# A change to a kernel

A Trainium2 kernel in Tile for eight cores. Each change is traced through the code before it is run; then its result is given, and at the end why.

## The inputs

From the reference program:

~~~python
D_MODEL = 1024
BATCH = 1
SEQ = 512
DEPTH = 1
CHUNK = 64
POOL_WINDOWS = (2, 4, 8, 16)
POOL_GROUPS = len(POOL_WINDOWS)
D_POOL = D_MODEL // 2
POOL_GC = D_POOL // POOL_GROUPS
RWKV_HEAD = 64
D_RWKV = D_MODEL
RWKV_HEADS = D_RWKV // RWKV_HEAD
D_DECAY_LORA = 64
D_AAA_LORA = 64
D_GATE_LORA = 160
D_FF = 4 * D_MODEL
N_BRANCH = 2
D_SHIFTED = 3 * D_RWKV + D_DECAY_LORA + D_AAA_LORA + D_GATE_LORA
D_IN = D_POOL + D_SHIFTED + N_BRANCH * D_MODEL
SHIFT_SPLITS = (D_RWKV, 2 * D_RWKV, 3 * D_RWKV, 3 * D_RWKV + D_DECAY_LORA,
                3 * D_RWKV + D_DECAY_LORA + D_AAA_LORA)
ALPHA = (2 * DEPTH) ** 0.25
BETA = (8 * DEPTH) ** -0.25
LN_EPS = 1e-5
GN_EPS = 64e-5
kernel_name = "hybrid_pool_rwkv7_adaln_deepnorm"
_drawn_inputs = setup_float32
def setup_float32(seed: int = 0) -> dict:
    key = jax.random.key(0)
    ks = jax.random.split(key, 28)
    L = DEPTH
    def nrm(k, shape, scale):
        return jax.random.normal(k, shape, jnp.float32) * scale
    return {
        "x": nrm(ks[0], (BATCH, SEQ, D_MODEL), 1.0),
        "c": nrm(ks[1], (BATCH, D_MODEL), 1.0),
        "w_ada": nrm(ks[2], (L, D_MODEL, 6 * D_MODEL), 0.5 * D_MODEL ** -0.5),
        "b_ada": nrm(ks[3], (L, 6 * D_MODEL), 0.02),
        "w_in": nrm(ks[4], (L, D_MODEL, D_IN), D_MODEL ** -0.5),
        "mu_shift": jax.random.uniform(ks[5], (L, D_SHIFTED), jnp.float32),
        "pool_mix": nrm(ks[6], (L, POOL_GROUPS, POOL_GC, POOL_GC), POOL_GC ** -0.5),
        "pool_scale": 1.0 + nrm(ks[7], (L, D_POOL), 0.1),
        "w_pool_up": nrm(ks[8], (L, D_POOL, D_MODEL), D_POOL ** -0.5),
        "w0": jax.random.uniform(ks[9], (L, D_RWKV), jnp.float32, -4.0, 1.0),
        "w_decay_up": nrm(ks[10], (L, D_DECAY_LORA, D_RWKV), 0.5 * D_DECAY_LORA ** -0.5),
        "a0": nrm(ks[11], (L, D_RWKV), 0.5),
        "w_aaa_up": nrm(ks[12], (L, D_AAA_LORA, D_RWKV), 0.5 * D_AAA_LORA ** -0.5),
        "w_gate_up": nrm(ks[13], (L, D_GATE_LORA, D_RWKV), D_GATE_LORA ** -0.5),
        "k_k": 0.85 + nrm(ks[14], (L, D_RWKV), 0.05),
        "k_a": 1.0 + nrm(ks[15], (L, D_RWKV), 0.05),
        "r_k": nrm(ks[16], (L, RWKV_HEADS, RWKV_HEAD), 0.1),
        "gn_g": 1.0 + nrm(ks[17], (L, D_RWKV), 0.05),
        "gn_b": nrm(ks[18], (L, D_RWKV), 0.02),
        "w_rwkv_up": nrm(ks[19], (L, D_RWKV, D_MODEL), D_RWKV ** -0.5),
        "w_out": nrm(ks[20], (L, D_MODEL, D_MODEL), BETA * D_MODEL ** -0.5),
        "ln1_g": 1.0 + nrm(ks[21], (L, D_MODEL), 0.05),
        "ln1_b": nrm(ks[22], (L, D_MODEL), 0.02),
        "w_ff1": nrm(ks[23], (L, D_MODEL, D_FF), D_MODEL ** -0.5),
        "w_ff2": nrm(ks[24], (L, D_FF, D_MODEL), BETA * D_FF ** -0.5),
        "ln2_g": 1.0 + nrm(ks[25], (L, D_MODEL), 0.05),
        "ln2_b": nrm(ks[26], (L, D_MODEL), 0.02),
    }
def setup_float32(seed=0):
    import zlib
    import numpy as np
    out = dict(_drawn_inputs(seed))
    spreads = {}
    factors = {'w_decay_up': 5.059,
     'k_k': 8.0,
     'k_a': 5.424,
     'gn_g': 7.825,
     'gn_b': 28.394,
     'ln1_b': 2.713,
     'ln2_b': 2.806,
     'pool_scale': 3.348}
    for name, (base, spread) in spreads.items():
        noise = np.random.default_rng([zlib.crc32(name.encode()), seed]).standard_normal(out[name].shape)
        drawn = base * np.exp(spread * noise) if base else spread * noise
        out[name] = __import__('jax').numpy.asarray(drawn.astype(out[name].dtype))
    for name, factor in factors.items():
        out[name] = (out[name] * factor).astype(out[name].dtype)
    return out
def setup_inputs():
    return {k: jnp.asarray(v).astype(jnp.bfloat16) for k, v in setup_float32(0).items()}
~~~

## The kernel

This version passes the check below. Parts that the changes do not touch are left out, as marked.

~~~python
import math
import numpy as np
import concourse.bass as bass
import concourse.tile as tile
from concourse import mybir
from concourse.libnrt import PhysicalAddress, logical_to_physical_core_id
from concourse.kernels.custom_comms.operand import get_peer_info
AF = mybir.ActivationFunctionType
ALU = mybir.AluOpType
BF = mybir.dt.bfloat16
F32 = mybir.dt.float32
AX = ("core_a", "core_b", "hbm")
GROUPS = [list(range(8))]
ALPHA = 2.0 ** 0.25
LN_EPS = 1e-5
GN_EPS = 64e-5
E05 = math.exp(-0.5)
NBIAS = 8
def input_shard_spec():
    return {
        "c": (None, AX),
        "w_ada": (None, AX, None),
        "w0": (None, AX), "a0": (None, AX), "k_k": (None, AX), "k_a": (None, AX),
        "r_k": (None, AX, None), "gn_g": (None, AX), "gn_b": (None, AX),
        "w_decay_up": (None, None, AX), "w_aaa_up": (None, None, AX), "w_gate_up": (None, None, AX),
        "w_ff1": (None, None, AX), "w_ff2": (None, AX, None),
    }
# ... lines 28 to 50 left out
    def __init__(self, t, q):
        self.t, self.q = t, q
    def __getitem__(self, parts):
        return self.t[parts, self.q, :]
class _Ordered:
    def __init__(self, tc, eng):
        self.tc, self.eng, self.on, self.last = tc, eng, False, None
    def __getattr__(self, name):
        f = getattr(self.eng, name)
        def call(*a, **k):
            r = f(*a, **k)
            if self.on and hasattr(r, "ins"):
                if self.last is not None:
                    self.tc.add_manual_dep(r.ins, self.last.ins.name, mybir.DependencyInfo(mybir.DependencyClass.NoSync, mybir.DependencyReason.DATA), reason="issue order")
                self.last = r
            return r
        return call
def kernel(tc, ins, outs):
# ... lines 69 to 86 left out
    SY = nc.sync
    V, S_, T_, P_ = (_Ordered(tc, e) for e in (nc.vector, nc.scalar, nc.tensor, nc.gpsimd))
    def ordered(on):
        for e in (V, S_, T_):
            e.on = on
    from contextlib import ExitStack
    with tc.sbuf_pool(name="keep", bufs=1) as keep, tc.psum_pool(name="ps", bufs=1) as pp:
# ... lines 94 to 96 left out
        def sb(shape, dt=BF, tag=None, bufs=1):
            cnt[0] += 1
            if tag:
                return cur[0].tile(shape, dt, name=f"t{cnt[0]}", tag=tag, bufs=bufs)
            return cur[0].tile(shape, dt, name=f"t{cnt[0]}")
        def kp(shape, dt=BF):
            cnt[0] += 1
            return keep.tile(shape, dt, name=f"k{cnt[0]}")
        def ps(shape, dt=F32):
            cnt[0] += 1
            return pp.tile(shape, dt, name=f"p{cnt[0]}", tag="ps", bufs=8)
        def const(val):
            t = kp([128, 1], F32)
            P_.memset(t[:], val)
            return t
        pid_s = SY.partition_id()
        pid_a = nc.scalar.partition_id()
        def after(d, *gates):
            for g in gates:
                if g is not None:
                    tc.add_manual_dep(d.ins, g.ins.name, mybir.DependencyInfo(mybir.DependencyClass.Sync, mybir.DependencyReason.DATA), reason="load order")
            return d
# ... lines 119 to 145 left out
        wkvr = sb([128, 3, 8, 128], tag="wp1")
        wk, wv, wr = (wkvr[:, i] for i in range(3))
        wda = sb([128, 128])
        NCB = 512 + 8 * 64 + 128
# ... lines 150 to 161 left out
        def loads1(gate):
            def ld(**kw):
                return after(SY.dma_start(**kw), gate)
            ld(out=wlo[:, 5:8, 0:288], in_=lo_src[:, 5:8])
            ld(out=wk, in_=dcols(512 + 1024))
        def loads1b(gate):
            def ld(**kw):
                return after(SY.dma_start(**kw), gate)
            ld(out=wda[0:64, :], in_=ins["w_decay_up"][0])
            ld(out=wda[64:128, :], in_=ins["w_aaa_up"][0])
            ld(out=cb[:, 0:128], in_=t_cb[:, 0:128])
        def loads2(gate):
            hist = [None, None, None]
            def ld(**kw):
                d = after(SY.dma_start(**kw), gate, hist[-3])
                hist.append(d)
            def small(**kw):
                after(SY.dma_start(**kw), gate)
# ... lines 180 to 182 left out
            small(out=wg[0:32, 1, :], in_=ins["w_gate_up"][0][128:160])
            ld(out=wr, in_=dcols(512))
            ld(out=wgt[:, 0], in_=dcols(3872))
            small(out=win_[:].rearrange("p a b c -> p (a b c)"), in_=t_win[bass.ds(pid_s * 80, 80), :])
# ... lines 187 to 209 left out
        def gather(dst, src, pattern, rearr=False):
            with tc.collective(replica_groups=GROUPS, shared_outs=[dst], sems=1) as cc:
                (r,) = cc.sems
                if rearr:
                    inc = cc.remote_dma_broadcast_einops(dst, src, remote_sem=r, rearrange=pattern)
                else:
                    inc = cc.remote_dma_broadcast_einops(dst, src, remote_sem=r, repeat=pattern)
                cc.wait_inc(r, inc, acquire=[dst])
        S_.preload_act_table_set("sigmoid_and_others")
# ... lines 219 to 228 left out
        def modpart(wcol, n):
            p = ps([128, 512])
            for j in range(n):
                T_.matmul(p[:, j:j + 1], lhsT=wcol(j), rhs=cond[:], start=True, stop=True)
            part = sb([128, n], F32)
            loads1(V.tensor_copy(part[:], p[:, 0:n]))
            allp = sb([128, 8, n], F32)
            gather(allp[:], part[:], "R p f -> S p R f")
            return allp
        def modsum(allp, n):
            tot = sb([128, n], F32)
            V.tensor_reduce(out=tot[:], in_=allp[:].rearrange("p r j -> p j r"), axis=mybir.AxisListType.X, op=ALU.add)
            return tot
# ... lines 242 to 244 left out
        BY_ACT = (3, 6, 7)
        BY_DVE = (0, 1, 2, 4, 5)
# ... lines 247 to 273 left out
        def own(b, act):
            if act:
                return S_.activation(hmod[:, b, :], pxo(b), AF.Identity, bias=sh1[:, b:b + 1], scale=sc1[:, b:b + 1])
            else:
                V.tensor_scalar(out=hmod[:, b, :], in0=pxo(b), scalar1=sc1[:, b:b + 1], scalar2=sh1[:, b:b + 1], op0=ALU.mult, op1=ALU.add)
# ... lines 279 to 281 left out
        loa12 = sb([128, 8, 2, 64])
        front = tc.collective(replica_groups=GROUPS, shared_outs=[hTh[0][:], hTh[1][:], loa0[:], loa12[:]], sems=4)
        cc = front.__enter__()
        incs = [cc.remote_dma_broadcast_einops(hTh[i][:].rearrange("p r k t -> p r (k t)"), hmod[:, i * 4:i * 4 + 4, :].rearrange("p k t -> p (k t)"),
                                               remote_sem=cc.sems[i], repeat="R p f -> S p R f") for i in range(2)]
        cc.wait_inc(cc.sems[0], incs[0], acquire=[hTh[0][:]])
        V.tensor_tensor(out=hh[:], in0=pxh[:], in1=bc16(sc1[:]), op=ALU.mult)
        S_.copy(hown[:, :, 16:80], hmod[:])
# ... lines 290 to 294 left out
        def xo_evac():
            S_.activation(xo[:, 0:3], pxoh[0][:, 0:3], AF.Copy, scale=ALPHA)
            S_.activation(xo[:, 4:6], pxoh[0][:, 3:5], AF.Copy, scale=ALPHA)
            S_.activation(xo[:, 3:4], pxoh[1][:, 0:1], AF.Copy, scale=ALPHA)
            S_.activation(xo[:, 6:8], pxoh[1][:, 1:3], AF.Copy, scale=ALPHA)
# ... lines 300 to 322 left out
        V.tensor_tensor(out=kk2[:], in0=col(5), in1=col(5), op=ALU.mult)
        inc = cc.remote_dma_broadcast_einops(loa0[:], lo0[:], remote_sem=cc.sems[2], repeat="R p f -> S p R f")
        cc.wait_inc(cc.sems[1], incs[1], acquire=[hTh[1][:]])
        hist, ld = loads2(g_lo)
        cc.wait_inc(cc.sems[2], inc, acquire=[loa0[:]])
        inc2 = cc.remote_dma_broadcast_einops(loa12[:].rearrange("p r m t -> p r (m t)"), lo12[:].rearrange("p a b -> p (a b)"), remote_sem=cc.sems[3], repeat="R p f -> S p R f")
        cc.wait_inc(cc.sems[3], inc2, acquire=[loa12[:]])
        front.__exit__(None, None, None)
        HF = (0, 1)
        smask = sb([128, 4, 64], F32)
        P_.memset(smask[:], 1.0)
        P_.memset(smask[:, :, 0:1], 0.0)
        def proj(w, hf, ks=range(8), p=None):
            p = ps([128, 256]) if p is None else p
            for k in ks:
                T_.matmul(p[:], lhsT=w[:, k, :], rhs=hTh[k // 4][:, hf * 4:hf * 4 + 4, k % 4, :], start=k == 0, stop=k == 7)
            return p
        flp = lambda t: t.rearrange("p a b -> p (a b)")
        fl = lambda t: t[:].rearrange("p a b -> p (a b)")
        half = lambda dt=BF, tag=None: sb([128, 4, 64], dt, tag=tag)
        hsl = lambda hf: slice(hf * 256, hf * 256 + 256)
        VEC = lambda n, dt=BF, tag=None: [[half(dt, tag and f"{tag}{i}{f}") for f in HF] for i in range(n)]
        tA, tB = sb([128, 513], F32), sb([128, 513], F32)
        for t in (tA, tB):
            P_.memset(t[:, 0:1], 0.0)
        def shift_s(p, t, i, hf):
            S_.activation(t[:, 1 + 256 * hf:257 + 256 * hf], p[:], AF.Copy, scale=col(i))
        def shift_all(p, t, i):
            S_.activation(t[:, 1:513], p[:], AF.Copy, scale=col(i))
        def shift_v(p, t, i, hf, o):
            V.scalar_tensor_tensor(out=fl(o), in0=p, scalar=omu[:, i:i + 1], in1=t[:, hsl(hf)], op0=ALU.mult, op1=ALU.add)
        ksq, kk, km, rinv, rim = VEC(5, tag="sv")
        k0, v0, r0, sa, k2, E3, kkn, at, bn, bt, kt, rt, bp, kq, dP = VEC(15)
        sgz, L = VEC(2, F32)
        E1 = [sb([128, 4, 65]) for _ in HF]
# ... lines 358 to 364 left out
        mm = sb([128, 4, 64])
        sigq = []
        def gates_gen():
            for s in range(2):
                for hf in HF:
                    p = ps([128, 256])
                    for i in range(4):
                        proj(wgt[:, s], hf, range(2 * i, 2 * i + 2), p)
                        if i < 3:
                            yield
                    def ev(p=p, s=s, hf=hf):
                        x = sb([128, 256], F32, tag="gx", bufs=4)
                        V.tensor_scalar(out=x[:], in0=p[:], scalar1=-80.0, scalar2=None, op0=ALU.max)
                        sigq.append(lambda: S_.activation(x[:], x[:], AF.Exp, scale=-1.0))
                        sigq.append(lambda: S_.activation(x[:], x[:], AF.Ln, bias=c_one[:]))
                        sigq.append(lambda: S_.activation(gsd[:, hf * 4:hf * 4 + 4, s, :], x[:].rearrange("p (a b) -> p a b", b=64), AF.Exp, scale=-1.0))
                    yield ev
        gates = gates_gen()
        def sig(n=1):
            for _ in range(n):
                if sigq:
                    sigq.pop(0)()
        def fill_gates(n=1, hold=False):
            for _ in range(n):
                ev = next(gates, None)
                if ev and not hold:
                    ev()
            return ev
        def prod(hf, n):
            if n == 1:
                V.scalar_tensor_tensor(out=fl(kkn[hf]), in0=fl(rinv[hf]), scalar=1e12, in1=fl(kk[hf]), op0=ALU.min, op1=ALU.mult)
            elif n == 2:
                V.tensor_tensor(out=fl(bn[hf]), in0=fl(kkn[hf]), in1=fl(sa[hf]), op=ALU.mult)
            elif n == 3:
                V.tensor_tensor(out=bt[hf][:], in0=bn[hf][:], in1=E3[hf][:], op=ALU.mult)
            else:
                V.tensor_tensor(out=at[hf][:], in0=kkn[hf][:], in1=E1[hf][:, :, 0:64], op=ALU.mult)
        gs = sb([128, 512])
        def gate(pg, f):
            T_.matmul(pg[:, hsl(f)], lhsT=wg[:, 0, :], rhs=loa12[:, f * 4:f * 4 + 4, 0, :], start=True, stop=False)
            T_.matmul(pg[:, hsl(f)], lhsT=wg[0:32, 1, :], rhs=loa12[0:32, f * 4:f * 4 + 4, 1, :], start=False, stop=True)
        pk = [proj(wk, hf, range(4)) for hf in HF]
        pz = [ps([128, 256]) for _ in HF]
        pa = [ps([128, 256]) for _ in HF]
# ... lines 409 to 412 left out
        for hf in HF:
            proj(wk, hf, range(4, 8), pk[hf])
        for hf in HF:
            S_.activation(fl(sgz[hf]), pz[hf][:], AF.Sigmoid, bias=col(3))
        for hf in HF:
            S_.activation(fl(sa[hf]), pa[hf][:], AF.Sigmoid, bias=col(4))
            if hf == 0:
                shift_s(pk[1], tA, 1, 1)
        S_.preload_act_table_set("natural_log_exp_and_others")
        pn = [ps([128, 256]) for _ in HF]
        V.tensor_scalar(out=tA[:, 1:257], in0=pk[0][:], scalar1=col(1), scalar2=None, op0=ALU.mult)
        for hf in HF:
            shift_v(pk[hf][:], tA, 1, hf, k0[hf])
        for hf in HF:
            V.scalar_tensor_tensor(out=fl(ksq[hf]), in0=fl(k0[hf]), scalar=kk2[:], in1=fl(k0[hf]), op0=ALU.mult, op1=ALU.mult)
        for hf in HF:
            V.tensor_tensor_scan(out=fl(L[hf]), data0=fl(smask), data1=fl(sgz[hf]), initial=0.0, op0=ALU.mult, op1=ALU.add)
        pv, pr = ps([128, 512]), ps([128, 512])
        proj(wv, 0, p=pv[:, hsl(0)])
        for hf in HF:
            T_.matmul(pn[hf][:], lhsT=ones_h, rhs=fl(ksq[hf]), start=True, stop=True)
        proj(wv, 1, p=pv[:, hsl(1)])
        for hf in HF:
            P_.tensor_scalar(out=fl(kk[hf]), in0=fl(k0[hf]), scalar1=col(5), scalar2=None, op0=ALU.mult)
# ... lines 437 to 440 left out
        for f in HF:
            gate(pg, f)
        proj(wr, 0, p=pr[:, hsl(0)])
        lnn = [sb([128, 256], F32, tag="sh", bufs=3) for _ in HF]
        def a_ln(hf):
            S_.activation(lnn[hf][:], pn[hf][:], AF.Ln, bias=c_nb[:], scale=2.0 ** 30)
        def a_rinv(hf):
            S_.activation(fl(rinv[hf]), lnn[hf][:], AF.Exp, bias=c_15[:], scale=-0.5)
        def a_e1(hf):
            return S_.activation(E1[hf][:, :, 1:65], L[hf][:], AF.Exp, scale=-E05)
        def a_e3(hf):
            S_.activation(fl(E3[hf]), fl(L[hf]), AF.Exp, scale=E05)
# ... lines 453 to 459 left out
        a_e3(1)
        shift_all(pv, tB, 2)
        for n in (1, 2, 4, 3):
            prod(0, n)
# ... lines 464 to 477 left out
            yield
            p = ps([128, 4, 64])
            for g in range(4):
                for i in range(2):
                    T_.matmul(p[:, g, :], lhsT=u[:, g * 128:(g + 1) * 128], rhs=win_[:, i, g, :], start=i == 0, stop=i == 1)
            V.tensor_copy(mm[:], p[:])
            yield
        filler = fill_gen()
        def fill(n=1):
            for _ in range(n):
                next(filler, None)
        def big(w, nm):
            for h in range(4):
                ld(out=w[:, h * 2:h * 2 + 2], in_=ins[nm][0][h * 256:(h + 1) * 256].rearrange("(k p) c -> p k c", p=128))
        big(wru, "w_rwkv_up")
        big(wout, "w_out")
        HS = (slice(0, 64), slice(64, 128))
        def hps(dt=F32):
            return ps([128, 4, 64], dt)
        def pairs(hf, terms, dt=F32, p=None):
            p = hps(dt) if p is None else p
            for c in range(4):
                for h in range(2):
                    for i, (l, r) in enumerate(terms):
                        T_.matmul(p[HS[h], c, :], lhsT=l(h, c), rhs=r(h, c), start=i == 0, stop=i == len(terms) - 1)
            return p
        tm = lambda t: (lambda h, c: t[HS[h], c, :])
        idm = lambda h, c: ident[HS[h], HS[h]]
        def evac(p, eng, rot=True):
            o = sb([128, 4, 64], tag="ev", bufs=16) if rot else half()
            if eng is S_:
                S_.copy(o[:], p[:])
            else:
                V.tensor_copy(o[:], p[:])
            return o
        def trans(hf, src):
            p = hps(BF)
            for c in range(4):
                for h in range(2):
                    T_.transpose(p[HS[h], c, :], src[HS[h], c, :], ident[HS[h], HS[h]])
            return p
        Nn, NT, Gm, P4, ID8 = VEC(5, tag="sv")
        DT, D, E1T, E2T, FT, P2, X1, X2 = VEC(8)
        for f in HF:
            P_.memset(X1[f][:], 0.0)
            P_.memset(X2[f][:], 0.0)
        def vadd(o, p, other):
            V.tensor_tensor(out=o[:], in0=p[:], in1=other, op=ALU.add)
            return o
        def vmask(o, p, m):
            V.tensor_tensor(out=o[:], in0=p[:], in1=bc4(m), op=ALU.mult)
            return o
        def pl_(o, a, b, op=ALU.mult):
            P_.tensor_tensor(out=o[:], in0=a[:], in1=b, op=op)
        pc2 = kp([128, 64], F32)
        col2 = lambda i: pc2[:, i:i + 1]
        def params():
            ptr2 = ps([128, 128], BF)
            T_.transpose(ptr2[:], prow2[:], ident[:])
            S_.copy(pc2[:], ptr2[:, 0:64])
        gg = sb([128, 512])
        bv = [half(), half()]
        bb = [half(), half()]
        rkm = sb([128, 128])
        rk = [half(), half()]
        D2, D2T, D4, D4T, W1, U0, QT, vt, akT, att, akv, btt, ktt, rbT, rkT = ([None, None] for _ in range(15))
        part2 = sb([128, 32], F32)
        allp2 = kp([128, 8, 32], F32)
        def mod_part2():
            p = ps([128, 32])
            for j in range(32):
                T_.matmul(p[:, j:j + 1], lhsT=wada2[j // 16][:, j % 16 * 128:(j % 16 + 1) * 128], rhs=cond[:], start=True, stop=True)
                if j % 8 == 7:
                    if j == 31:
                        S_.copy(part2[:], p[:])
                    yield
        mp2 = mod_part2()
        def rmask(f):
            pm_ = ps([128, 2, 4, 64])
            p = [pairs(f, [(tm(t[f]), tm(rt[f]))], p=pm_[:, i]) for i, t in enumerate((bt, kt))]
            def masks(n):
                if n:
                    rkT[f] = vmask(half(), p[1], mUPI)
                else:
                    rbT[f] = vmask(half(), p[0], mUPN)
            return masks
        def qt(f):
            QT[f] = evac(pairs(f, [(idm, tm(rt[f])), (tm(W1[f]), tm(rbT[f]))]), S_, False)
        def bonus(f):
            pb = pbo[:, hsl(f)]
            T_.matmul(pb, lhsT=rkm[:], rhs=fl(rk[f]), start=True, stop=True)
            return lambda: V.tensor_tensor(out=fl(bv[f]), in0=pb, in1=fl(v0[f]), op=ALU.mult)
        def bias(f):
            t = half(F32)
            P_.tensor_scalar(out=fl(t), in0=fl(bv[f]), scalar1=col2(9), scalar2=None, op0=ALU.add)
            P_.tensor_tensor(out=fl(bb[f]), in0=fl(t), in1=gs[:, hsl(f)], op=ALU.mult)
        P_.on = True
        wpu = [sb([128, 2, 1024], tag="wp0"), sb([128, 2, 1024], tag="wa")]
        p1 = pairs(0, [(tm(bt[0]), tm(at[0]))])
        p2 = pairs(0, [(tm(at[0]), tm(bt[0]))])
        proj(wr, 1, range(4), pr[:, hsl(1)])
        for n in (1, 2, 4, 3):
            prod(1, n)
        vmask(DT[0], p1, mDT)
        vmask(D[0], p2, mD)
        abS_ = [evac(p1, S_)]
        S_.copy(gs[:], pg[:])
        p1 = pairs(1, [(tm(bt[1]), tm(at[1]))])
        p2 = pairs(1, [(tm(at[1]), tm(bt[1]))])
        vmask(DT[1], p1, mDT)
        abS_.append(evac(p1, S_))
        vmask(D[1], p2, mD)
        PTb = [E1[f][:, :, 64:65].to_broadcast([128, 4, 64]) for f in HF]
        PTn = sb([128, 8, 1])
        for hf in HF:
            S_.activation(PTn[:, hf * 4:hf * 4 + 4, :], E1[hf][:, :, 64:65], AF.Copy, scale=-1.0)
        for f in HF:
            pl_(kt[f], k2[f], E3[f][:])
        for f in HF:
            pl_(FT[f], DT[f], bc4(mID), ALU.add)
        for f in HF:
            pl_(E1T[f], abS_[f], bc4(mE1T))
        for f in HF:
            pl_(bp[f], bt[f], PTn[:, f * 4:f * 4 + 4, :].to_broadcast([128, 4, 64]))
        for f in HF:
            pl_(E2T[f], abS_[f], bc4(mE2T))
        for f in HF:
            pl_(kq[f], kt[f], PTb[f])
        for h in range(2):
            after(P_.dma_start(out=wpu[h][:], in_=ins["w_pool_up"][0][h * 256:(h + 1) * 256].rearrange("(k p) c -> p k c", p=128)), g_e1)
        shift_v(pv[:, hsl(0)], tB, 2, 0, v0[0])
        for f in HF:
            pA = pairs(f, [(tm(DT[f]), tm(D[f]))])
            pB = pairs(f, [(tm(D[f]), tm(DT[f]))])
            D2[f] = evac(pA, V)
            D2T[f] = evac(pB, S_)
        shift_v(pv[:, hsl(1)], tB, 2, 1, v0[1])
        proj(wr, 1, range(4, 8), pr[:, hsl(1)])
        shift_all(pr, tA, 0)
        fill_gates(2)
        for f in HF:
            pA = pairs(f, [(tm(D2T[f]), tm(D2[f]))])
            pB = pairs(f, [(tm(D2[f]), tm(D2T[f]))])
            pC = pairs(f, [(idm, tm(FT[f])), (tm(D2[f]), tm(FT[f]))])
            D4[f] = evac(pA, V)
            D4T[f] = evac(pB, S_)
            S_.copy(P2[f][:], pC[:])
        shift_v(pr[:, hsl(0)], tA, 0, 0, r0[0])
        fill_gates(2)
        for f in HF:
            pA = pairs(f, [(tm(D4T[f]), tm(D4[f]))])
            pB = pairs(f, [(idm, tm(P2[f])), (tm(D4[f]), tm(P2[f]))])
            vadd(ID8[f], pA, bc4(mID))
            S_.copy(P4[f][:], pB[:])
        shift_v(pr[:, hsl(1)], tA, 0, 1, r0[1])
        params()
        fill_gates(2)
        for f in HF:
            pA = pairs(f, [(tm(P4[f]), tm(ID8[f]))])
            pB = pairs(f, [(tm(ID8[f]), tm(P4[f]))])
            V.tensor_copy(Nn[f][:], pA[:])
            S_.copy(NT[f][:], pB[:])
        sig(2)
        for f in HF:
            pl_(rt[f], r0[f], E1[f][:, :, 1:65])
        for f in HF:
            pl_(rk[f], r0[f], k2[f][:])
        P_.tensor_scalar(out=rkm[:], in0=ones_h, scalar1=col2(7), scalar2=None, op0=ALU.mult)
        def cols(t, a):
            return lambda h, c: t[HS[h], c, :].rearrange("p (q b s) -> p q b s", q=2, b=2)[:, :, a, :]
        c4 = lambda t, a: t[:].rearrange("p c (q b s) -> p (c q) b s", q=2, b=2)[:, :, a, :]
        c4p = lambda t: t[:].rearrange("p c (q s) -> p (c q) s", q=2)
        def pairs32(hf, terms):
            p = ps([128, 4, 32])
            for c in range(4):
                for h in range(2):
                    for i, (l, r) in enumerate(terms):
                        T_.matmul(p[HS[h], c, :], lhsT=l(h, c), rhs=r(h, c), start=i == 0, stop=i == len(terms) - 1)
            return p
        for f in HF:
            pA = pairs32(f, [(tm(E1T[f]), cols(Nn[f], 0))])
            V.tensor_copy(c4(X1[f], 0), c4p(pA))
        akp = [pairs(f, [(tm(kt[f]), tm(at[f]))]) for f in HF]
        fill(1)
        akT[0] = vmask(half(), akp[0], mUP)
        for f in HF:
            pA = pairs32(f, [(tm(NT[f]), cols(X1[f], 0))])
            pB = pairs32(f, [(idm, cols(NT[f], 1)), (tm(X1[f]), cols(NT[f], 1))])
            V.tensor_tensor(out=c4(Nn[f], 0), in0=c4p(pA), in1=c4(Nn[f], 0), op=ALU.add)
            S_.copy(c4(NT[f], 1), c4p(pB))
        vtp = [pairs(f, [(tm(v0[f]), lambda h, c: cen[HS[h], HS[h]])]) for f in HF]
        for f in HF:
            vt[f] = evac(vtp[f], S_, False)
        akT[1] = vmask(half(), akp[1], mUP)
        fill_gates(2)
        fill(2)
        sig(2)
        for f in HF:
            pA = pairs32(f, [(tm(E2T[f]), lambda h, c, f=f: Nn[f][HS[h], c, 0:32])])
            V.tensor_copy(X2[f][:, :, 0:32], pA[:])
        pat = [trans(f, at[f]) for f in HF]
        fill(1)
        for f in HF:
            pA = pairs32(f, [(tm(X2[f]), lambda h, c, f=f: NT[f][HS[h], c, 32:64])])
            V.tensor_tensor(out=NT[f][:, :, 32:64], in0=pA[:], in1=NT[f][:, :, 32:64], op=ALU.add)
        for f in HF:
            att[f] = evac(pat[f], V, False)
        for f in HF:
            akv[f] = evac(pairs(f, [(tm(akT[f]), tm(vt[f]))]), S_, False)
        for f in HF:
            P_.tensor_tensor(out=dP[f][:], in0=bc4(mID), in1=PTb[f], op=ALU.mult)
        for f in HF:
            btt[f] = evac(trans(f, bp[f]), S_, False)
        fill_gates(4)
        fill(1)
        MT = NT
        for f in HF:
            pA = pairs(f, [(tm(MT[f]), tm(att[f]))])
            pB = pairs(f, [(tm(MT[f]), tm(akv[f]))])
            W1[f] = evac(pA, V, False)
            U0[f] = evac(pB, S_, False)
        for f in HF:
            ktt[f] = evac(trans(f, kq[f]), S_, False)
        V.tensor_scalar(out=gg[:], in0=gs[:], scalar1=col2(8), scalar2=None, op0=ALU.mult)
        of = kp([128, 8, 64])
        oa = kp([128, 8, 64])
        Sst = sb([128, 8, 64])
        Hs = []
        def gh(f):
            pA = pairs(f, [(tm(W1[f]), tm(btt[f]))])
            vadd(Gm[f], pA, dP[f][:])
            p = pairs(f, [(tm(btt[f]), tm(U0[f])), (tm(ktt[f]), tm(vt[f]))])
            Hs.append(half(F32))
            if f == 0:
                S_.copy(Sst[:, 1, :], p[:, 0, :])
            S_.copy(Hs[f][:], p[:])
        def gn_gen(lo, hi):
            n, f = (hi - lo), lo // 4
            q = slice(lo % 4, lo % 4 + n)
            pq_ = po_[lo // 2 - f][:]
            osq, rst, y1, y2 = (sb([128, n, 64])[:] for i in range(4))
            gsl = gg[:].rearrange("p (c t) -> p c t", t=64)[:, lo:hi, :]
            S_.square(osq, pq_)
            V.tensor_tensor(out=y1, in0=pq_, in1=gsl, op=ALU.mult)
            yield
            pvar = hps()[:, 0:n, :]
            T_.matmul(flp(pvar), lhsT=j64, rhs=flp(osq), start=True, stop=True)
            yield
            lnv = sb([128, 256], F32, tag="sh", bufs=3)[:, 0:n * 64]
            S_.activation(lnv, flp(pvar), AF.Ln, bias=c_gneps[:])
            yield
            S_.activation(flp(rst), lnv, AF.Exp, scale=-0.5)
            yield
            V.tensor_tensor(out=y2, in0=y1, in1=rst, op=ALU.mult)
            yield
            V.tensor_tensor(out=of[:, lo:hi, :], in0=y2, in1=bb[f][:, q, :], op=ALU.add)
            yield
        nx = lambda g: next(g, None)
        def step(c):
            e = c - 1
            if e:
                V.tensor_tensor(out=Sst[:, c, :], in0=pch[e % 2][:, e // 2, :], in1=Hs[e // 4][:, e % 4, :], op=ALU.add)
            if c < 7:
                for h in range(2):
                    T_.matmul(pch[c % 2][HS[h], c // 2, :], lhsT=Gm[c // 4][HS[h], c % 4, :], rhs=Sst[HS[h], c, :], start=True, stop=True)
        po = lambda c: _Row(po_[0], c) if c < 4 else _Row(po_[c // 2 - 1], c % 2)
        def out1(c):
            f, q = c // 4, c % 4
            for h in range(2):
                o = po(c)[HS[h]]
                T_.matmul(o, lhsT=U0[f][HS[h], q, :], rhs=rbT[f][HS[h], q, :], start=True, stop=False)
                T_.matmul(o, lhsT=vt[f][HS[h], q, :], rhs=rkT[f][HS[h], q, :], start=False, stop=c == 0)
        def out2(c):
            f, q = c // 4, c % 4
            for h in range(2):
                T_.matmul(po(c)[HS[h]], lhsT=Sst[HS[h], c, :], rhs=QT[f][HS[h], q, :], start=False, stop=True)
        gh(0)
        mid = tc.collective(replica_groups=GROUPS, shared_outs=[allp2[:], gal[:], oa[:]], sems=3)
        mc = mid.__enter__()
        pch = [ps([128, 4, 64]) for _ in range(2)]
        pbo = ps([128, 512])
        bo = [bonus(f) for f in HF]
        step(1)
        for f in HF:
            bo[f]()
            bias(f)
        gh(1)
        rm0 = rmask(0)
        po_ = [hps(), ps([128, 2, 64]), ps([128, 2, 64])]
        gn = [gn_gen(0, 4), gn_gen(4, 6), gn_gen(6, 8)]
        def warm(n, rhs):
            pw = ps([128, 512])
            for _ in range(n):
                T_.matmul(pw[:], lhsT=ident[:], rhs=rhs, start=True, stop=True)
        def pool_up():
            pyp = ps([128, 8, 64])
            for b in range(8):
                for g in range(4):
                    T_.matmul(pyp[:, b, :], lhsT=wpu[g // 2][:, g % 2, b * 128:(b + 1) * 128], rhs=mp[:, g, :], start=g == 0, stop=g == 3)
                yield pyp
        step(2)
        rm0(0)
        fill_gates(2)
        sig(2)
        step(3)
        gev = fill_gates(2, True)
        sig(2)
        step(4)
        gev()
        rm1 = rmask(1)
        step(5)
        sig(12)
        ginc = mc.remote_dma_broadcast_einops(gal[:], gsd[:].rearrange("p a s t -> p a (s t)"), remote_sem=mc.sems[0], rearrange="R p S f -> S p R f")
        qt(0)
        rm1(0)
        fill(1)
        step(6)
        rm0(1)
        qt(1)
        fill(2)
        out1(0)
        out1(1)
        out2(1)
        rm1(1)
        step(7)
        for c in (2, 3):
            out1(c)
            out2(c)
        nx(gn[0])
        fill(1)
        for c in (4, 5):
            out1(c)
            out2(c)
        nx(gn[1])
        for c in (6, 7):
            out1(c)
            out2(c)
        nx(gn[2])
        for g in (0, 1):
            nx(gn[g])
        fill(1)
        nx(gn[2])
        nx(gn[0])
        nx(gn[1])
        nx(gn[0])
        nx(gn[2])
        nx(gn[1])
        nx(gn[2])
        warm(1, wru[:, 0, 0:512])
        for _ in range(2):
            nx(mp2)
        pmx = hps()
        for g in range(4):
            T_.matmul(pmx[:, g, :], lhsT=pmix[:, g, :], rhs=mm[:, g, :], start=True, stop=True)
        nx(gn[0])
        mp = sb([128, 4, 64])
        V.tensor_tensor(out=mp[:], in0=pmx[:], in1=pc2[:, 13:17].unsqueeze(2).to_broadcast([128, 4, 64]), op=ALU.mult)
        nx(gn[0])
        for g in (1, 2, 1, 2):
            nx(gn[g])
        for _ in range(2):
            nx(mp2)
        warm(1, wru[:, 0, 0:512])
        pup = pool_up()
        for _ in range(8):
            pyp = next(pup)
        warm(2, wru[:, 0, 0:512])
        pinc = mc.remote_dma_broadcast_einops(allp2[:], part2[:], remote_sem=mc.sems[2], repeat="R p f -> S p R f")
        oinc = mc.remote_dma_broadcast_einops(oa[:], of[:], remote_sem=mc.sems[1], rearrange="R p S f -> S p R f")
        g_of = V.last
        for h in range(2):
            after(SY.dma_start(out=wf1[:, h * 4:h * 4 + 4], in_=ins["w_ff1"][0][h * 512:(h + 1) * 512].rearrange("(k p) c -> p k c", p=128)), g_of)
        mc.wait_inc(mc.sems[0], ginc, acquire=[gal[:]])
        mc.wait_inc(mc.sems[1], oinc, acquire=[oa[:]])
        mc.wait_inc(mc.sems[2], pinc, acquire=[allp2[:]])
        mid.__exit__(None, None, None)
        xo_evac()
        yp = kp([128, 8, 64])
        V.tensor_tensor(out=yp[:], in0=pyp[:], in1=sg[:, :, 0, :], op=ALU.mult)
        def scale1(lo, hi):
            for k in range(lo, hi):
                V.tensor_scalar(out=wf1[:, k, :], in0=wf1[:, k, :], scalar1=A2[:, k:k + 1], scalar2=None, op0=ALU.mult)
        stack.close()
        stack = ExitStack()
        cur[0] = stack.enter_context(tc.sbuf_pool(name="phase_b", bufs=1, reuse_waits="tile"))
        hl = lambda: [sb([128, 4, 64]) for _ in HF]
        b4 = lambda i: slice(i * 4, i * 4 + 4)
        parts = [(0, 4), (4, 6), (6, 8)]
        pyr = [ps([128, b - a, 64]) for a, b in parts]
        mi = [None] * 8
        for i, (lo, hi) in enumerate(parts):
            for b in range(lo, hi):
                for r in range(8):
                    T_.matmul(pyr[i][:, b - lo, :], lhsT=wru[:, r, b * 128:(b + 1) * 128], rhs=oa[:, r, :], start=r == 0, stop=r == 7)
            yr, m_ = sb([128, hi - lo, 64]), sb([128, hi - lo, 64])
            g_yr = V.tensor_tensor(out=yr[:], in0=pyr[i][:], in1=sg[:, lo:hi, 1, :], op=ALU.mult)
            V.tensor_tensor(out=m_[:], in0=yr[:], in1=yp[:, lo:hi, :], op=ALU.add)
            for b in range(lo, hi):
                mi[b] = m_[:, b - lo, :]
        for h in range(2):
            after(SY.dma_start(out=wf2[:, h * 2:h * 2 + 2], in_=ins["w_ff2"][0][h * 256:(h + 1) * 256].rearrange("(k p) c -> p k c", p=128)), g_yr)
        for i_, nm in ((0, "ln2_g"), (1, "ln2_b")):
            for h in range(2):
                after(SY.dma_start(out=g2b[h * 64:h * 64 + 64, i_, :], in_=ins[nm][:, h * 512:h * 512 + 512].to_broadcast([64, 512])), g_yr)
        gt1_ = sb([128, 8], F32)
        V.tensor_reduce(out=gt1_[:], in_=allp2[:, :, 0:8].rearrange("p r j -> p j r"), axis=mybir.AxisListType.X, op=ALU.add)
        gt1 = sb([128, 8], F32)
        V.scalar_tensor_tensor(out=gt1[:], in0=gt1_[:], scalar=1.0, in1=pcb[:, 16:24], op0=ALU.add, op1=ALU.add)
        mb2 = kp([128, 24], F32)
        t4, t2 = sb([128, 4, 24], F32), sb([128, 2, 24], F32)
        P_.tensor_tensor(out=t4[:], in0=allp2[:, 0:4, 8:32], in1=allp2[:, 4:8, 8:32], op=ALU.add)
        P_.tensor_tensor(out=t2[:], in0=t4[:, 0:2], in1=t4[:, 2:4], op=ALU.add)
        P_.tensor_tensor(out=mb2[:], in0=t2[:, 0], in1=t2[:, 1], op=ALU.add)
        P_.tensor_tensor(out=mb2[:], in0=mb2[:], in1=pcb[:, 24:48], op=ALU.add)
        P_.tensor_scalar(out=mb2[:, 8:24], in0=mb2[:, 8:24], scalar1=1.0, scalar2=None, op0=ALU.add)
        sh2, sc2, gt2 = (mb2[:, i * 8:i * 8 + 8] for i in range(3))
        A2 = kp([128, 8], F32)
        P_.tensor_tensor(out=A2[:], in0=pc2[:, 17:25], in1=sc2, op=ALU.mult)
        B2 = kp([128, 8], F32)
        P_.tensor_tensor(out=B2[:], in0=pc2[:, 25:33], in1=sc2, op=ALU.mult)
        B2b = kp([128, 8])
        P_.tensor_tensor(out=B2b[:], in0=B2[:], in1=sh2, op=ALU.add)
        ag1 = kp([128, 16], F32)
        P_.tensor_scalar(out=ag1[:], in0=pc2[:, 17:33], scalar1=ALPHA, scalar2=None, op0=ALU.mult)
        pmo = [ps([128, 2, 64]) for _ in range(4)]
        xb, sq, xc = hl(), hl(), hl()
        bcs = lambda a: a.unsqueeze(1).to_broadcast([128, 4, 64])
        bcf = lambda a: a.unsqueeze(2).to_broadcast([128, 4, 64])
        pm, pq = ps([128, 64]), ps([128, 64])
        def mix(b, rs_):
            for r in rs_:
                T_.matmul(pmo[b // 2][:, b % 2, :], lhsT=wout[:, r, b * 128:(b + 1) * 128], rhs=mi[r], start=r == 0, stop=r == 7)
        for rs_ in (range(4), range(4, 6)):
            for b in range(0, 8, 2):
                mix(b, rs_)
        for b in range(0, 8, 2):
            mix(b, (6, 7))
            mix(b + 1, range(8))
        for q in range(4):
            i, h2 = q // 2, slice(q % 2 * 2, q % 2 * 2 + 2)
            for b in (q * 2, q * 2 + 1):
                V.scalar_tensor_tensor(out=xb[i][:, b % 4, :], in0=pmo[q][:, b % 2, :], scalar=gt1[:, b:b + 1], in1=xo[:, b, :], op0=ALU.mult, op1=ALU.add)
            if q == 3:
                V.tensor_tensor(out=sq[i][:, h2, :], in0=xb[i][:, h2, :], in1=xb[i][:, h2, :], op=ALU.mult)
            else:
                S_.square(sq[i][:, h2, :], xb[i][:, h2, :])
            for b in (q * 2, q * 2 + 1):
                T_.matmul(pm[:], lhsT=onesm, rhs=xb[i][:, b % 4, :], start=b == 0, stop=b == 7)
            for b in (q * 2, q * 2 + 1):
                T_.matmul(pq[:], lhsT=onesm, rhs=sq[i][:, b % 4, :], start=b == 0, stop=b == 7)
        pb1 = ps([128, 4])
        for m in range(4):
            for k in range(8):
                T_.matmul(pb1[:, m:m + 1], lhsT=wf1[:, k, m * 128:(m + 1) * 128], rhs=B2b[:, k:k + 1], start=k == 0, stop=k == 7)
        mu = sb([128, 64])
        V.tensor_copy(mu[:], pm[:])
        m2 = sb([128, 64], F32)
        S_.square(m2[:], pm[:])
        var = sb([128, 64], F32)
        V.tensor_tensor(out=var[:], in0=pq[:], in1=m2[:], op=ALU.subtract)
        for i in HF:
            V.tensor_tensor(out=xc[i][:], in0=xb[i][:], in1=bcs(mu[:]), op=ALU.subtract)
        rs = sb([128, 64])
        lv = sb([128, 64], F32)
        S_.activation(lv[:], var[:], AF.Ln, bias=c_lneps[:])
        S_.activation(rs[:], lv[:], AF.Exp, scale=-0.5)
        xn = hl()
        xp = [(0, 1), (1, 4), (4, 8)]
        for a, b in xp:
# ... lines 947 to 949 left out
        pieces = [(0, 4), (1, 5), (2, 6), (3,), (7,)]
        fs = [sb([128, 8, len(q), 64]) for q in pieces]
        fr = [sb([128, 8, len(q), 64]) for q in pieces]
        yt = [sb([128, 256]) for _ in HF]
        ya = [sb([128, 8, 256]) for _ in HF]
        tail = tc.collective(replica_groups=GROUPS, shared_outs=[a[:] for a in xa + fr + ya], sems=12)
        tcc = tail.__enter__()
        r3 = lambda t: t[:].rearrange("p a b c -> p a (b c)")
        xinc = [tcc.remote_dma_broadcast_einops(r3(xa[j]), xn[a // 4][:, a % 4:a % 4 + b - a, :].rearrange("p k t -> p (k t)"),
                                                remote_sem=tcc.sems[j], repeat="R p f -> S p R f") for j, (a, b) in enumerate(xp)]
        for j in range(3):
            tcc.wait_inc(tcc.sems[j], xinc[j], acquire=[xa[j][:]])
        warm(7, wru[:, 0, 0:512])
        scale1(0, 8)
# ... lines 964 to 986 left out
        def ff2(p, b, ms, t=slice(0, 512)):
            for m in ms:
                T_.matmul(p[:], lhsT=wf2[:, m, b * 128:(b + 1) * 128], rhs=hf1[:, m, t], start=m == 0, stop=m == 3)
        for j, q in enumerate(pieces):
            if q == (7,):
                pp2 = [ps([128, 256]) for _ in HF]
                for i in HF:
                    ff2(pp2[i], 7, range(4), hsl(i))
                S_.copy(fs[j][:, 0:4, 0, :], pp2[0][:].rearrange("p (a t) -> p a t", t=64))
                V.tensor_copy(fs[j][:, 4:8, 0, :], pp2[1][:].rearrange("p (a t) -> p a t", t=64))
            else:
# ... lines 998 to 1001 left out
                for i, b in enumerate(q):
                    ff2(pp2[i], b, (3,) if j == 0 else range(4))
                    (S_.copy if i == 0 else V.tensor_copy)(fs[j][:, :, i, :], pp2[i][:].rearrange("p (a t) -> p a t", t=64))
            finc.append(tcc.remote_dma_broadcast_einops(r3(fr[j]), r3(fs[j]), remote_sem=tcc.sems[3 + j], rearrange="R p S f -> S p R f"))
        for j, q in enumerate(pieces):
            tcc.wait_inc(tcc.sems[3 + j], finc[j], acquire=[fr[j][:]])
        pt0, pt1 = ps([128, 384]), ps([128, 128])
        bst = sb([128, 2, 6], F32)
# ... lines 1010 to 1042 left out
        for arm in tc.SwitchCoreId([mybir.EngineType.Pool, mybir.EngineType.SP, mybir.EngineType.Activation], n=128):
# ... lines 1044 to 1046 left out
            for n, (q, h) in enumerate(yp_):
                tcc.remote_dma(ya[q][HS[h], rank, :], yt[q][HS[h]], remote_sem=tcc.sems[8 + n], pid=peer.peer_pid, routing_id=peer.peer_routing_id, dma_engine_mask=peer.peer_dma_mask)
            if rank == 0:
                for n, (q, h) in enumerate(yp_):
                    tcc.wait_inc(tcc.sems[8 + n], sum(get_peer_info(c, chip[0]).peer_dma_mask.bit_count() for c in chip), acquire=[ya[q][HS[h]]])
                    (SY, nc.scalar)[h].dma_start(out=ov[h][:, :, q * 256:q * 256 + 256], in_=ya[q][HS[h]])
        tail.__exit__(None, None, None)
        stack.close()
~~~

## The check

Each version is built for the chip and then run in the instruction-level simulator with its race detector on. The run must end, and the outputs must be finite and agree with the reference within bounds. A version can fail by a data race, a semaphore race, a deadlock, NaN or inf, wrong values, a read of memory that it has not written, or a refusal by the build. The simulator fills memory that was never written with NaN and refuses most reads of bytes that still belong to an earlier tile. Tile gives a tile its slot at its first write; tiles of one tag take their slots in the order in which the code first writes them, while other ready work may be reordered; a deadlock over slots is found when the kernel is built.

## Change 1, to the kernel above

~~~diff
--- before.py
+++ after.py
@@ -575,7 +575,6 @@
         wpu = [sb([128, 2, 1024], tag="wp0"), sb([128, 2, 1024], tag="wa")]
         p1 = pairs(0, [(tm(bt[0]), tm(at[0]))])
         p2 = pairs(0, [(tm(at[0]), tm(bt[0]))])
-        proj(wr, 1, range(4), pr[:, hsl(1)])
         for n in (1, 2, 4, 3):
             prod(1, n)
         vmask(DT[0], p1, mDT)
@@ -584,6 +583,7 @@
         S_.copy(gs[:], pg[:])
         p1 = pairs(1, [(tm(bt[1]), tm(at[1]))])
         p2 = pairs(1, [(tm(at[1]), tm(bt[1]))])
+        proj(wr, 1, range(4), pr[:, hsl(1)])
         vmask(DT[1], p1, mDT)
         abS_.append(evac(p1, S_))
         vmask(D[1], p2, mD)
@@ -605,16 +605,14 @@
             pl_(kq[f], kt[f], PTb[f])
         for h in range(2):
             after(P_.dma_start(out=wpu[h][:], in_=ins["w_pool_up"][0][h * 256:(h + 1) * 256].rearrange("(k p) c -> p k c", p=128)), g_e1)
-        shift_v(pv[:, hsl(0)], tB, 2, 0, v0[0])
         for f in HF:
             pA = pairs(f, [(tm(DT[f]), tm(D[f]))])
             pB = pairs(f, [(tm(D[f]), tm(DT[f]))])
             D2[f] = evac(pA, V)
             D2T[f] = evac(pB, S_)
-        shift_v(pv[:, hsl(1)], tB, 2, 1, v0[1])
+        shift_v(pv[:, hsl(0)], tB, 2, 0, v0[0])
         proj(wr, 1, range(4, 8), pr[:, hsl(1)])
         shift_all(pr, tA, 0)
-        fill_gates(2)
         for f in HF:
             pA = pairs(f, [(tm(D2T[f]), tm(D2[f]))])
             pB = pairs(f, [(tm(D2[f]), tm(D2T[f]))])
@@ -622,14 +620,14 @@
             D4[f] = evac(pA, V)
             D4T[f] = evac(pB, S_)
             S_.copy(P2[f][:], pC[:])
-        shift_v(pr[:, hsl(0)], tA, 0, 0, r0[0])
+        shift_v(pv[:, hsl(1)], tB, 2, 1, v0[1])
         fill_gates(2)
         for f in HF:
             pA = pairs(f, [(tm(D4T[f]), tm(D4[f]))])
             pB = pairs(f, [(idm, tm(P2[f])), (tm(D4[f]), tm(P2[f]))])
             vadd(ID8[f], pA, bc4(mID))
             S_.copy(P4[f][:], pB[:])
-        shift_v(pr[:, hsl(1)], tA, 0, 1, r0[1])
+        shift_v(pr[:, hsl(0)], tA, 0, 0, r0[0])
         params()
         fill_gates(2)
         for f in HF:
@@ -637,6 +635,7 @@
             pB = pairs(f, [(tm(ID8[f]), tm(P4[f]))])
             V.tensor_copy(Nn[f][:], pA[:])
             S_.copy(NT[f][:], pB[:])
+        shift_v(pr[:, hsl(1)], tA, 0, 1, r0[1])
         sig(2)
         for f in HF:
             pl_(rt[f], r0[f], E1[f][:, :, 1:65])
@@ -654,10 +653,11 @@
                     for i, (l, r) in enumerate(terms):
                         T_.matmul(p[HS[h], c, :], lhsT=l(h, c), rhs=r(h, c), start=i == 0, stop=i == len(terms) - 1)
             return p
+        akp = [pairs(f, [(tm(kt[f]), tm(at[f]))]) for f in HF]
         for f in HF:
             pA = pairs32(f, [(tm(E1T[f]), cols(Nn[f], 0))])
             V.tensor_copy(c4(X1[f], 0), c4p(pA))
-        akp = [pairs(f, [(tm(kt[f]), tm(at[f]))]) for f in HF]
+        fill_gates(2)
         fill(1)
         akT[0] = vmask(half(), akp[0], mUP)
         for f in HF:
@@ -786,9 +786,10 @@
         gev()
         rm1 = rmask(1)
         step(5)
+        sig(len(sigq) - 1)
+        qt(0)
         sig(12)
         ginc = mc.remote_dma_broadcast_einops(gal[:], gsd[:].rearrange("p a s t -> p a (s t)"), remote_sem=mc.sems[0], rearrange="R p S f -> S p R f")
-        qt(0)
         rm1(0)
         fill(1)
         step(6)
@@ -804,18 +805,17 @@
             out1(c)
             out2(c)
         nx(gn[0])
-        fill(1)
         for c in (4, 5):
             out1(c)
             out2(c)
-        nx(gn[1])
         for c in (6, 7):
             out1(c)
             out2(c)
+        fill(1)
+        nx(gn[1])
         nx(gn[2])
         for g in (0, 1):
             nx(gn[g])
-        fill(1)
         nx(gn[2])
         nx(gn[0])
         nx(gn[1])
@@ -823,6 +823,8 @@
         nx(gn[2])
         nx(gn[1])
         nx(gn[2])
+        fill(1)
+        nx(gn[0])
         warm(1, wru[:, 0, 0:512])
         for _ in range(2):
             nx(mp2)
@@ -832,7 +834,6 @@
         nx(gn[0])
         mp = sb([128, 4, 64])
         V.tensor_tensor(out=mp[:], in0=pmx[:], in1=pc2[:, 13:17].unsqueeze(2).to_broadcast([128, 4, 64]), op=ALU.mult)
-        nx(gn[0])
         for g in (1, 2, 1, 2):
             nx(gn[g])
         for _ in range(2):
@@ -842,8 +843,8 @@
         for _ in range(8):
             pyp = next(pup)
         warm(2, wru[:, 0, 0:512])
+        oinc = mc.remote_dma_broadcast_einops(oa[:], of[:], remote_sem=mc.sems[1], rearrange="R p S f -> S p R f")
         pinc = mc.remote_dma_broadcast_einops(allp2[:], part2[:], remote_sem=mc.sems[2], repeat="R p f -> S p R f")
-        oinc = mc.remote_dma_broadcast_einops(oa[:], of[:], remote_sem=mc.sems[1], rearrange="R p S f -> S p R f")
         g_of = V.last
         for h in range(2):
             after(SY.dma_start(out=wf1[:, h * 4:h * 4 + 4], in_=ins["w_ff1"][0][h * 512:(h + 1) * 512].rearrange("(k p) c -> p k c", p=128)), g_of)
~~~

### Trace

1. The hunks, in order.
 - `proj(wr, 1, range(4), ...)` goes from before `prod(1, n)` to after `pairs(1)`: bank of `pr`, columns 256:512.
 - `shift_v` for `pv` halves 0/1 and `pr` halves 0/1 each move one stage later; the first `fill_gates(2)` goes. Touched: `pv`, `pr`, `tA`, `tB`, `v0`, `r0`, tag `ps`.
 - `akp` moves before the X1 loop; `fill_gates(2)` is added after that loop.
 - `sig(len(sigq) - 1)` and `qt(0)` go before `sig(12)`.
 - `fill(1)` and `nx(gn[..])` are reordered.
 - `oinc` now precedes `pinc`: sems 1 and 2.

2. `wr` half 1. The `k == 0` matmul carries `start`, which by the Trainium skill's PSUM page clears written-bits over the whole bank and leaves data. Does that hurt half 0? `proj(wr, 0, p=pr[:, hsl(0)])` ran k 0..7 before it, so no later matmul adds to half 0. `range(4, 8)` follows with start False, and nothing else starts in `pr` between. `shift_all(pr, tA, 0)` still follows it. Closed.

3. Delayed shifts: who reads `v0` and `r0` first? `v0` is read in `vtp` and later in `bonus`; both `shift_v(pv ...)` now stand before the ID8 loop. `r0` is read by `pl_(rt[f], r0[f], ...)`, which follows `shift_v(pr[:, hsl(1)], ...)` and `sig(2)`. Is `tB` or `tA` overwritten meanwhile? `tB` is written by `shift_all(pv, tB, 2)` only; `tA` is rewritten by `shift_all(pr, tA, 0)`, after the `k0` shifts read it, and not again in printed lines. fill_gen is partly left out. Closed by those placements.

4. PSUM slots: can eight run out? `pxoh` is read only in `xo_evac`, so its two tiles stay. With `pv`, `pr`, `pg`, `p1`, `p2` the first count is 7; `pg` goes at `S_.copy(gs[:], pg[:])`. D2 loop: 2 + pv + pr + 2 = 6. D4 loop: `pv` now lives through it, 2 + pv + pr + pA, pB, pC = 7; the passing code had the gate tile there in place of `pv`. For f=1, the f=0 tiles are freed by `D4[f] = evac(pA, V)`, the `D4T` evac and the `P2` copy, all earlier in code and needing no later matmul. ID8 loop: `pv` is gone, 2 + pr + gate + 2 = 6. Nn loop: `pr` stays, the first gate tile is evacuated; 5. X1: 2 + akp 2 + one `pairs32` tile, 5, or 6 with both. Then gate step 5 opens a tile: 5. Every count is at most 8 in code order, and the engines issue in that order, so no cycle.

5. Gate counts. Sixteen steps are needed, four per tile. After: 2, 2, 2, 2, 4, 2, 2 = 16, as before. Step 4, after `params()`, runs the first ev and queues 3; `sig(2)` leaves 1. Step 8 adds 3, and `sig(2)` leaves 2; step 12 adds 3, making 5. The two later `sig(2)` leave 1. Step 16 is held, so `gev` is not None; it adds 3, making 4. `sig(3)` runs three, `qt(0)` issues, and `sig(12)` runs the last Exp into `gsd` before `ginc`. Closed.

6. Does `qt(0)` have its inputs? `rbT[0]` comes from `rm0(0)`, `W1[0]` and `rt[0]` earlier. Slots: pxoh 2, pch 2, both `pm_`, the filler's tile, qt tile = 8. Fits.

7. `akp` earlier: it reads `kt` and `at`. `pl_(kt[f], k2[f], E3[f][:])` precedes on GpSimd and depends on no later matmul. `akT[0]`, `akT[1]` still follow it.

8. Tail generators, six stages each. `gn[0]`: after out 3, in the (0, 1) loop, Ln, Exp, then y2 before `warm`, then `of` after `pmx`: six. `gn[1]` and `gn[2]`: four plus two each. Stage 1 of `gn[1]` follows `out2(5)`, that of `gn[2]` follows `out2(7)`. Could `po_` plus filler overflow? After `step(7)` pch is free: 2 + 3 + filler. `fill` calls total ten in both versions, all before `pmx` reads `mm`. Ln order over tag `sh` is unchanged.

9. `oinc` before `pinc`: `of` is finished by `for g in (1, 2, 1, 2)`, `part2` by the fourth `nx(mp2)`. Each send has its own semaphore and its own `wait_inc`, and neither source depends on the other transfer. `V.last` is still the last `of` write. Closed.

10. Nothing reached a failure. The riskiest change is `pv` held through the D4 loop, closed at seven slots by the three evacuations. The forecast is a pass.

Verdict before the run: it passes the check (chance of passing: 92 in 100).

### Result

The version passed the check.

## Why change 1 passed

A near version read memory that it had not written, or went out of bounds:

~~~text
concourse.bass_interp.WorkerFailure: Worker process crashed during simulation: 1 (exit code 1), 2 (exit code 1), 3 (exit code 1), 4 (exit code 1), 5 (exit code 1), 6 (exit code 1), 7 (exit code 1), 8 (exit code 1)
Worker 1 raised RuntimeError: Attempt to read data for sbuf tensor t85_357 (id: 78) accessed memory that's uninitialized
(The other workers' errors are in this exception's `raised`, and on stderr.)
~~~

From that version to this one:

~~~diff
--- before.py
+++ after.py
@@ -636,4 +636,5 @@
             V.tensor_copy(Nn[f][:], pA[:])
             S_.copy(NT[f][:], pB[:])
+        shift_v(pr[:, hsl(1)], tA, 0, 1, r0[1])
         sig(2)
         for f in HF:
@@ -657,5 +658,4 @@
             pA = pairs32(f, [(tm(E1T[f]), cols(Nn[f], 0))])
             V.tensor_copy(c4(X1[f], 0), c4p(pA))
-        shift_v(pr[:, hsl(1)], tA, 0, 1, r0[1])
         fill_gates(2)
         fill(1)
~~~

The easiest place to break is the last delayed shift, which writes `r0[1]`. The loop `pl_(rt[f], r0[f], E1[f][:, :, 1:65])` reads it on GpSimd, and `pl_(rk[f], r0[f], k2[f][:])` follows. In this version `shift_v(pr[:, hsl(1)], tA, 0, 1, r0[1])` stands after the `Nn`/`NT` loop and before `sig(2)`, so the write is traced ahead of both reads and Tile orders them behind it.

In the near version the same line stood after the X1 loop, below both `pl_` loops. Tile takes dependencies from the order of accesses in the code, so a read traced first has no writer to wait for. The simulator stopped at a read of `t85_357` as "uninitialized". That name is not mapped to a variable in print; it is likely `r0[1]`, read by `pl_(rt[1], ...)`, because the only difference between the versions is the place of that shift.

The deciding rule, write in code order before the first read, comes from the code and the language's tracking of tile accesses; the message confirms the uninitialized read. The kernel before the change had this shift ahead of `params()`, earlier still. The simulator pass says nothing further about a chip.

The trace in hindsight. The forecast was right. Step 3 decided it: it places `shift_v(pr[:, hsl(1)], ...)` before `pl_(rt[f], r0[f], ...)`, exactly the order the near version lost. Step 10 instead calls `pv` held through the D4 loop the riskiest change.

Step 3 is false in "`tB` is written by `shift_all(pv, tB, 2)` only": `P_.memset(t[:, 0:1], 0.0)` also writes column 0 of `tA` and `tB`, earlier, so the conclusion stands. Step 4's "`pxoh` is read only in `xo_evac`" is not borne out either: `own` reads `pxo(b)`, whose definition is left out but whose blocks, split by `BY_DVE` and `BY_ACT`, match the two `pxoh` tiles. `xo_evac` still reads both tiles later, so counting them as two held slots stands.

Recounted and right: 16 gate steps, four queued gate activations before `sig(len(sigq) - 1)`, one of them left at `qt(0)`, ten `fill` units, six stages per generator, seven slots in the D4 loop. Step 3 and the filler part of step 8 rest on the partly left-out `fill_gen`. The pass settles the slot and send-order doubts for the simulator.

To carry over. When a producer is moved later past stages of a Tile kernel, find the first reader of its tile on every engine, GpSimd included, and check that the write still comes before it in the code.
